# Feed-forward prologue: four early gate blocks instead of three, a small pool shared by the LayerNorm bias and the fourth early tile, and reordered block transposes and sums

A Trainium2 kernel in Tile, reviewed for correctness before it was run.

## The reference

~~~python
import jax, jax.numpy as jnp
from jax import lax
import numpy as np
D_MODEL = 1024
BATCH = 1
SEQ = 1024
DEPTH = 1
HEAD_DIM = 64
N_HEADS = 8
DILATED_GROUPS = ((128, 1), (512, 4), (2048, 16))
N_GROUPS = len(DILATED_GROUPS)
ATTN_WIDTH = N_HEADS * HEAD_DIM
CONV_CHANNELS = 512
CONV_WIDTH = 31
D_FF = -(-8 * D_MODEL // (3 * 256)) * 256
ROPE_THETA = 10000.0
BLOCK = 128
LN_EPS = 1e-5
QKV_COLS = N_GROUPS * 3 * ATTN_WIDTH
IN_COLS = QKV_COLS + 2 * CONV_CHANNELS + 2 * D_MODEL
kernel_name = "hybrid_dilated_attn_conformer_conv_deepnorm"
def layer_norm(x, g, b):
    xf = x.astype(jnp.float32)
    mu = jnp.mean(xf, axis=-1, keepdims=True)
    var = jnp.mean(jnp.square(xf - mu), axis=-1, keepdims=True)
    y = (xf - mu) * lax.rsqrt(var + LN_EPS)
    return (y * g.astype(jnp.float32) + b.astype(jnp.float32)).astype(x.dtype)
def rotary_tables(seq_len):
    inv_freq = 1.0 / (ROPE_THETA ** (jnp.arange(0, HEAD_DIM, 2, dtype=jnp.float32) / HEAD_DIM))
    ang = jnp.arange(seq_len, dtype=jnp.float32)[:, None] * inv_freq[None, :]
    return jnp.cos(ang)[:, None, :], jnp.sin(ang)[:, None, :]
def apply_rotary(x, cos, sin):
    xf = x.astype(jnp.float32)
    x1, x2 = jnp.split(xf, 2, axis=-1)
    return jnp.concatenate([x1 * cos - x2 * sin, x2 * cos + x1 * sin], axis=-1).astype(x.dtype)
def dilated_window_attention(q, k, v, window, dilation):
    B, S, H, Dh = q.shape
    n_keys = window // dilation
    L = S // dilation
    n_blk = -(-L // BLOCK)
    Lp = n_blk * BLOCK
    def by_residue(a):
        return a.reshape(B, L, dilation, H, Dh).transpose(0, 2, 1, 3, 4)
    qb = jnp.pad(by_residue(q), ((0, 0), (0, 0), (0, Lp - L), (0, 0), (0, 0)))
    qb = qb.reshape(B, dilation, n_blk, BLOCK, H, Dh)
    pad_k = ((0, 0), (0, 0), (BLOCK, Lp - L), (0, 0), (0, 0))
    kp = jnp.pad(by_residue(k), pad_k)
    vp = jnp.pad(by_residue(v), pad_k)
    def band(a):
        prev = a[:, :, :Lp].reshape(B, dilation, n_blk, BLOCK, H, Dh)
        cur = a[:, :, BLOCK:].reshape(B, dilation, n_blk, BLOCK, H, Dh)
        return jnp.concatenate([prev, cur], axis=3)
    kb, vb = band(kp), band(vp)
    s = jnp.einsum('brnqhd,brnkhd->brnhqk', qb, kb,
                   preferred_element_type=jnp.float32) * (Dh ** -0.5)
    iq = jnp.arange(BLOCK)[:, None]
    ik = jnp.arange(2 * BLOCK)[None, :]
    dist = iq + BLOCK - ik
    k_pos = jnp.arange(n_blk)[:, None, None] * BLOCK - BLOCK + ik[None]
    mask = (dist >= 0) & (dist <= n_keys) & (k_pos >= 0)
    s = jnp.where(mask[None, None, :, None], s, -jnp.inf)
    m = jnp.max(s, axis=-1, keepdims=True)
    p = jnp.exp(s - m)
    den = jnp.sum(p, axis=-1, keepdims=True)
    o = jnp.einsum('brnhqk,brnkhd->brnqhd', p, vb.astype(jnp.float32))
    o = o / den.transpose(0, 1, 2, 4, 3, 5)
    lse = (m + jnp.log(den))[..., 0].transpose(0, 1, 2, 4, 3)
    o = o.reshape(B, dilation, Lp, H, Dh)[:, :, :L].transpose(0, 2, 1, 3, 4).reshape(B, S, H, Dh)
    lse = lse.reshape(B, dilation, Lp, H)[:, :, :L].transpose(0, 2, 1, 3).reshape(B, S, H)
    return o, lse
def hybrid_mixer(x, w_in, conv_w, conv_b, conv_ln_g, conv_ln_b, w_attn_out, w_conv_out, w_o):
    B, S, _ = x.shape
    h = x @ w_in
    qkv = h[..., :QKV_COLS].reshape(B, S, N_GROUPS, 3, N_HEADS, HEAD_DIM)
    conv_in = h[..., QKV_COLS:QKV_COLS + 2 * CONV_CHANNELS]
    gates = jax.nn.sigmoid(h[..., QKV_COLS + 2 * CONV_CHANNELS:].astype(jnp.float32)).astype(x.dtype)
    g_attn, g_conv = jnp.split(gates, 2, axis=-1)
    cos, sin = rotary_tables(S)
    outs, lses = [], []
    for g, (window, dilation) in enumerate(DILATED_GROUPS):
        q = apply_rotary(qkv[:, :, g, 0], cos, sin)
        k = apply_rotary(qkv[:, :, g, 1], cos, sin)
        o, lse = dilated_window_attention(q, k, qkv[:, :, g, 2], window, dilation)
        outs.append(o)
        lses.append(lse)
    wts = jax.nn.softmax(jnp.stack(lses, axis=0), axis=0)
    o = jnp.sum(wts[..., None] * jnp.stack(outs, axis=0), axis=0).astype(x.dtype)
    y_attn = o.reshape(B, S, ATTN_WIDTH) @ w_attn_out
    a, b = jnp.split(conv_in, 2, axis=-1)
    u = a * jax.nn.sigmoid(b)
    u = lax.conv_general_dilated(u, conv_w[:, None, :].astype(u.dtype), window_strides=(1,),
                                 padding=[(CONV_WIDTH - 1, 0)],
                                 dimension_numbers=('NWC', 'WIO', 'NWC'),
                                 feature_group_count=CONV_CHANNELS) + conv_b
    u = jax.nn.silu(layer_norm(u, conv_ln_g, conv_ln_b))
    y_conv = u @ w_conv_out
    merged = g_attn * y_attn + g_conv * y_conv
    return merged @ w_o
def swiglu_ffn(x, w_gate, w_up, w_down):
    return (jax.nn.silu(x @ w_gate) * (x @ w_up)) @ w_down
def setup_inputs(seed: int = 0) -> dict:
    key = jax.random.key(seed)
    ks = jax.random.split(key, 17)
    f32 = jnp.float32
    beta = (8 * DEPTH) ** -0.25
    nrm = lambda k, shape, scale: jax.random.normal(k, shape, f32) * scale
    return {
        "x": jax.random.normal(ks[0], (BATCH, SEQ, D_MODEL), f32),
        "w_in": nrm(ks[1], (DEPTH, D_MODEL, IN_COLS), D_MODEL ** -0.5),
        "conv_w": nrm(ks[2], (DEPTH, CONV_WIDTH, CONV_CHANNELS), CONV_WIDTH ** -0.5),
        "conv_b": nrm(ks[3], (DEPTH, CONV_CHANNELS), 0.02),
        "conv_ln_g": 1.0 + nrm(ks[4], (DEPTH, CONV_CHANNELS), 0.05),
        "conv_ln_b": nrm(ks[5], (DEPTH, CONV_CHANNELS), 0.02),
        "w_attn_out": nrm(ks[6], (DEPTH, ATTN_WIDTH, D_MODEL), ATTN_WIDTH ** -0.5),
        "w_conv_out": nrm(ks[7], (DEPTH, CONV_CHANNELS, D_MODEL), CONV_CHANNELS ** -0.5),
        "w_o": nrm(ks[8], (DEPTH, D_MODEL, D_MODEL), beta * D_MODEL ** -0.5),
        "ln1_g": 1.0 + nrm(ks[9], (DEPTH, D_MODEL), 0.05),
        "ln1_b": nrm(ks[10], (DEPTH, D_MODEL), 0.02),
        "w_ffn_gate": nrm(ks[11], (DEPTH, D_MODEL, D_FF), D_MODEL ** -0.5),
        "w_ffn_up": nrm(ks[12], (DEPTH, D_MODEL, D_FF), D_MODEL ** -0.5),
        "w_ffn_down": nrm(ks[13], (DEPTH, D_FF, D_MODEL), beta * D_FF ** -0.5),
        "ln2_g": 1.0 + nrm(ks[14], (DEPTH, D_MODEL), 0.05),
        "ln2_b": nrm(ks[15], (DEPTH, D_MODEL), 0.02),
    }
def reference(x, w_in, conv_w, conv_b, conv_ln_g, conv_ln_b, w_attn_out, w_conv_out, w_o,
              ln1_g, ln1_b, w_ffn_gate, w_ffn_up, w_ffn_down, ln2_g, ln2_b):
    alpha = (2 * DEPTH) ** 0.25
    for l in range(DEPTH):
        mix = hybrid_mixer(x, w_in[l], conv_w[l], conv_b[l], conv_ln_g[l], conv_ln_b[l],
                           w_attn_out[l], w_conv_out[l], w_o[l])
        x = layer_norm(alpha * x + mix, ln1_g[l], ln1_b[l])
        ff = swiglu_ffn(x, w_ffn_gate[l], w_ffn_up[l], w_ffn_down[l])
        x = layer_norm(alpha * x + ff, ln2_g[l], ln2_b[l])
    return x
_drawn_inputs = setup_inputs
def setup_inputs(seed=0):
    import zlib
    import numpy as np
    out = dict(_drawn_inputs(seed))
    spreads = {}
    factors = {'conv_b': 8.0, 'conv_ln_g': 5.715, 'conv_ln_b': 8.0, 'ln1_b': 2.806, 'ln2_b': 2.869}
    for name, (base, spread) in spreads.items():
        noise = np.random.default_rng([zlib.crc32(name.encode()), seed]).standard_normal(out[name].shape)
        drawn = base * np.exp(spread * noise) if base else spread * noise
        out[name] = __import__('jax').numpy.asarray(drawn.astype(out[name].dtype))
    for name, factor in factors.items():
        out[name] = (out[name] * factor).astype(out[name].dtype)
    return out
~~~

## The kernel before

This version passed the check below.

Parts that the change does not touch are left out, as marked.

~~~python
from collections import deque
from contextlib import ExitStack
import numpy as np
import concourse.bass as bass
import concourse.tile as tile
from concourse import mybir
from concourse._compat import with_exitstack
F32 = mybir.dt.float32
F32R = mybir.dt.float32r
AF = mybir.ActivationFunctionType
ALU = mybir.AluOpType
PSUM = bass.MemoryType.PSUM
DRAM = bass.MemoryType.DRAM
P = 128
WBUFS = 5
S = 1024
D = 1024
HALF = 512
NFF = 22
NEARLY = 3
NK = 11
FFN_ORDER = [k + NK * c for k in range(NK) for c in range(2)]
TAPS = 31
LN_EPS = 1e-5
ALPHA = 2.0 ** 0.25
NEG = -2.0e38
BIG = 3.0e38
PHASE1 = (
    [("conv", 0), ("V", 0)] + [("P", 0, p) for p in range(4)]
    + [("conv", 1), ("V", 1)] + [("P", 1, p) for p in range(4)]
    + [("conv", 2), ("V", 2), ("P", 2, 0), ("conv", 3)] + [("P", 2, p) for p in range(1, 4)]
)
@with_exitstack
def hybrid_layer(ctx: ExitStack, tc, wst, xT, xr, cosT, sinT, mask2, mask1, identc, convp, lnrows, out):
    nc = tc.nc
    pe, act, dve, sp = nc.tensor, nc.scalar, nc.vector, nc.sync
    consts = ctx.enter_context(tc.tile_pool(name="consts", bufs=1))
    xpool = ctx.enter_context(tc.tile_pool(name="xpool", bufs=2))
    wraw = ctx.enter_context(tc.tile_pool(name="wraw", bufs=3))
    wsplit = ctx.enter_context(tc.tile_pool(name="wsplit", bufs=WBUFS))
    stage = ctx.enter_context(tc.tile_pool(name="stage", bufs=3))
    psum = ctx.enter_context(tc.tile_pool(name="psum", bufs=1, space=PSUM))
    dram = ctx.enter_context(tc.tile_pool(name="dram", bufs=1, space=DRAM))
    pvd = [dram.tile([HALF, S], F32, name=f"pvd{g}") for g in range(3)]
    vd = [None] + [dram.tile([S, HALF], F32, name=f"vd{g}") for g in (1, 2)]
    std = [dram.tile([S, 16], F32, name=f"std{g}") for g in range(2)]
    ctd = dram.tile([24, S], F32, name="ctd")
    cvd = [dram.tile([P, S], F32, name=f"cvd{c}") for c in range(4)]
    yd = [dram.tile([P, D], F32, name=f"yd{i}") for i in range(8)]
    hd = {n: [dram.tile([P, HALF], F32, name=f"hd{n}_{k}") for k in range(NK)]
          for n in ("A11", "A12", "A22", "S1", "S2", "S3", "S4")}
    twd = [dram.tile([P, D], F32, name=f"twd{k}") for k in range(NFF)]
    gd = [[dram.tile([P, S], F32, name=f"gd{a}_{d}") for d in range(8)] for a in range(2)]
    def split(src, hi, lo):
        act.activation(hi, src, AF.Copy)
        dve.tensor_sub(lo, src, hi.bitcast(F32))
    state = {"raw": 0, "split": 0, "due": 0.0}
    raws = {}
    splits = {}
    unit_pool = [lambda u: wraw]
    n_units = wst.shape[0] - NFF
    def fetch(upto):
        while state["raw"] < min(upto, n_units):
            u = state["raw"]
            t = unit_pool[0](u).tile([P, 1024], F32, tag="raw", name="raw")
            state["load"] = sp.dma_start(t, wst[u]).ins
            raws[u] = t
            state["raw"] += 1
    def prepare(upto):
        while state["split"] < min(upto, n_units):
            u = state["split"]
            fetch(u + 1)
            hi = wsplit.tile([P, 1024], F32R, tag="wh", name="wh")
            lo = wsplit.tile([P, 1024], F32R, tag="wl", name="wl")
            split(raws.pop(u), hi, lo)
            splits[u] = (hi, lo)
            state["split"] += 1
            fetch(u + 4)
    taken = [0]
    def take(live=1, ahead=2):
        ahead = min(ahead, WBUFS - live)
        u = taken[0]
        taken[0] += 1
        prepare(u + 1 + ahead)
        return splits.pop(u)
    def take_into(w):
        u = taken[0]
        assert state["split"] == u
        taken[0] += 1
        fetch(u + 1)
        split(raws.pop(u), *w)
        state["split"] += 1
        fetch(u + 4)
        return w
    def as_cols(w):
        return tuple(t.rearrange("p (k m) -> p k m", m=P) for t in w)
    def as_rows(w):
        return tuple(t.rearrange("p (k n) -> p k n", n=HALF) for t in w)
    env = {}
    deferred = []
    background = deque()
    pending = deque()
    waiting = []
    pipe = [None, None, None]
    tick = [False]
    mm_tags = [["mm0", "mm1", "mm2"]]
    mm_next = [0]
    def mm_tile():
        tags = mm_tags[0]
        t = tags[mm_next[0] % len(tags)]
        mm_next[0] += 1
        return psum.tile([P, HALF], F32, tag=t, name=t)
    def pump():
        busy = pending or any(p is not None for p in pipe)
        state["due"] += 1.0 if "m2" in env else 0.7 if busy else 1.5
        tick[0] = not tick[0]
        if busy and tick[0]:
# ... lines 118 to 120 left out
            if done is not None:
                att_pv(done)
            new = pending.popleft() if pending else None
            if new is not None:
                att_s(new)
# ... lines 126 to 157 left out
    ident = consts.tile([P, P], F32, name="ident")
    cp = consts.tile([P, 4, TAPS + 3], F32, name="cp")
    m2t = consts.tile([P, 256], F32, name="m2t")
    eps = consts.tile([P, 1], F32, name="eps")
    dve.memset(eps, LN_EPS)
    m1t = consts.tile([P, 64], F32, name="m1t")
    st = consts.tile([P, 3, 8, 2, 8], F32, name="st")
    stp = consts.tile([P, 2, 8, 2, 8], F32, name="stp")
    def x_tiles():
        return (xpool.tile([P, 8, HALF], F32R, tag="xh", name="xh"),
                xpool.tile([P, 8, HALF], F32R, tag="xl", name="xl"))
    X = []
# ... lines 170 to 177 left out
    def new_raw():
        return wraw.tile([P, 1024], F32, tag="raw", name="raw")
    def new_stage():
        return stage.tile([P, 1024], F32, tag="sp", name="rawx")
    def start():
        X.append(x_tiles())
        raw = [new_raw(), new_raw()]
        ws = [(wsplit.tile([P, 1024], F32R, tag="wh", name="wh"),
               wsplit.tile([P, 1024], F32R, tag="wl", name="wl")) for _ in range(2)]
# ... lines 187 to 205 left out
    warm = psum.tile([P, P], F32, tag="pv", name="pv")
# ... lines 207 to 219 left out
    a1 = p1.enter_context(tc.tile_pool(name="a1", bufs=1, reuse_waits="tile"))
    a2 = p1.enter_context(tc.tile_pool(name="a2", bufs=2, reuse_waits="tile"))
    a4 = p1.enter_context(tc.tile_pool(name="a4", bufs=4, reuse_waits="tile"))
    a8 = p1.enter_context(tc.tile_pool(name="a8", bufs=8, reuse_waits="tile"))
    cosF = a1.tile([P, S], F32, name="cosF")
    sinF = a1.tile([P, S], F32, name="sinF")
# ... lines 226 to 233 left out
    def natural_split(t, g):
        if g == 0:
            return t
        r = 4 if g == 1 else 16
        return t.rearrange("p (l r) -> p l r", r=r)
    def project_cols(w, h):
# ... lines 240 to 253 left out
    V = {}
    def values(g):
        ws = [as_rows(take(n)) for n in range(1, 5)]
        for i in range(8):
# ... lines 258 to 263 left out
            if g == 0:
                vt = a8.tile([P, HALF], F32, tag="v", name="v")
                V[0, i] = vt
                act.activation(vt, ps, AF.Copy)
            else:
                vt = a2.tile([P, HALF], F32, tag="out", name="vs")
# ... lines 270 to 274 left out
    def reload_values(g):
        for i in range(8):
            vt = a8.tile([P, HALF], F32, tag="v", name="v")
            V[g, i] = vt
            if g == 1:
                src = vd[1].rearrange("(h l r) c -> h r l c", h=2, r=4)
                sp.dma_start(vt, src[i // 4, i % 4])
            else:
                src = vd[2].rearrange("(l i r) (o c) -> i o l r c", i=8, r=2, o=2)
                for o in range(2):
                    sp.dma_start(vt[o * 64:o * 64 + 64, :].rearrange("l (r c) -> l r c", r=2), src[i, o])
    def rope(ps, g, h, put):
        sw = a2.tile([P, HALF], F32, tag="sw", name="sw")
        tcs = a2.tile([P, HALF], F32, tag="tcs", name="tcs")
# ... lines 289 to 298 left out
    def qk_tile():
        return a8.tile([P, S], F32, tag="qk", name="qk")
# ... lines 301 to 311 left out
    def softmax(u, i, hh, s, pt, msk):
        g, hd = u["g"], 2 * u["p"] + hh
        keep = st[:, 0, i] if g == 0 else stp[:, g - 1, i]
        mneg, den = keep[:, 0, hd:hd + 1], keep[:, 1, hd:hd + 1]
        dve.tensor_tensor_reduce(out=pt, in0=s, in1=msk, scale=-0.125, scalar=BIG,
                                 op0=ALU.add, op1=ALU.min, accum_out=mneg)
        act.activation(pt, pt, AF.Exp, bias=mneg, scale=-1.0, accum_out=den)
    def att_s(u):
        g, q, k = u["g"], u["q"], u["k"]
        two = (u["i"], u["i"] + 1)
        u["pt"] = [a4.tile([P, 2, 256], F32, tag="pt", name="pt") for _ in two]
        ss = [psum.tile([P, 2, 256], F32, tag="s%d" % hh, name="s%d" % hh) for hh in range(2)]
# ... lines 324 to 335 left out
        def keys(t, i):
            if g == 0:
                return t[:, max(i - 1, 0) * P:max(i - 1, 0) * P + 256]
            return t.rearrange("p (h x) -> p h x", h=2)[:, :, (i % 4) * P:(i % 4 + 1) * P]
        u["nb"] = [2 if i >= (1, 4)[g] else 1 for i in two]
        for n, i in enumerate(two):
            for hh in range(2):
# ... lines 343 to 351 left out
    def att_t(u):
        u["pT"] = []
        if u["g"] == 2:
            tp = psum.tile([P, 4, P], F32, tag="t0", name="t0")
            for n in range(2):
                pe.transpose(tp[:, n, :], u["pt"][n][:, 0, 0:P], ident)
            pT = a4.tile([P, 4, P], F32, tag="pT", name="pT")
# ... lines 359 to 361 left out
        for n, nb in enumerate(u["nb"]):
            tp = psum.tile([P, 4, P], F32, tag="t%d" % n, name="t%d" % n)
# ... lines 364 to 366 left out
            pT = a4.tile([P, 4, P], F32, tag="pT", name="pT")
# ... lines 368 to 370 left out
    def att_pv(u):
        g, p, i0 = u["g"], u["p"], u["i"]
        pv2 = psum.tile([P, 2, P], F32, tag="pv", name="pv")
        for n in range(2):
# ... lines 375 to 384 left out
            nb = u["nb"][n]
            keys = [i] if nb == 1 else [i - (1, 4)[g], i]
            for kb in range(nb):
                for hh in range(2):
# ... lines 389 to 391 left out
        if g == 2:
            if i0 == 0:
                pvs[0] = stage.tile([P, S], F32, tag="sp", name="pvs2")
# ... lines 395 to 400 left out
        if i0 % 4 == 0:
            pvs[0] = a2.tile([P, HALF], F32, tag="out", name="pvs")
# ... lines 403 to 407 left out
    def conv(c):
        wb, wa = as_cols(take(1)), as_cols(take(2))
        u = a1.tile([P, S + 32], F32, tag="u", name="u")
        dve.memset(u[:, 0:TAPS - 1], 0.0)
        for h in range(2):
            if c == 0 and h == 0:
                pb, pa = project_two(wb, wa, h)
            else:
                pb, pa = project_cols(wb, h), None
            sg = a2.tile([P, HALF], F32, tag="tcs", name="sg")
# ... lines 418 to 424 left out
    def taps(c, u):
        acc = stage.tile([P, S], F32, tag="sp", name="acc")
# ... lines 427 to 434 left out
    for item in PHASE1:
# ... lines 436 to 439 left out
        elif item[0] == "V":
            values(item[1])
        else:
            pair(item[1], item[2])
    p2 = ExitStack()
    def gate(a, d):
        w = as_cols(take())
        t = stage.tile([P, S], F32, tag="sp", name="gt")
# ... lines 448 to 452 left out
    def m2(dt=F32):
        return env["m2"].tile([P, HALF], dt, tag="m2", name="m2")
    def mix():
# ... lines 456 to 465 left out
        yield
        e1 = env["s1"]
        mx = e1.tile([P, 8, 8], F32, name="mx")
        ce = e1.tile([P, 8, 3, 8], F32, name="ce")
        z = e1.tile([P, 8, 8], F32, name="z")
        zt = e1.tile([P, 8, 8], F32, name="zt")
# ... lines 472 to 485 left out
        ct = stage.tile([P, S], F32, tag="sp", name="ct")
        for b in range(2):
            tp = psum.tile([P, 4, P], F32, tag="t%d" % b, name="t%d" % b)
# ... lines 489 to 494 left out
    def mix_outputs(h):
# ... lines 496 to 510 left out
        for p in range(4):
            cbs, pvt = nxt
            for g in range(3):
                pv = pvt[g]
                if g:
                    pv = pv.rearrange("p (r l) -> p l r", r=4 if g == 1 else 16)
                cbv = natural_split(cbs[g], g)
                dve.tensor_mul(cbv, cbv, pv)
# ... lines 519 to 525 left out
    def rsqrt_of(v, sd, r, t):
        dve.reciprocal(r, sd)
        if r.shape[-1] == 1:
            dve.scalar_tensor_tensor(t, r, v, r, op0=ALU.mult, op1=ALU.mult)
        else:
            dve.tensor_mul(t, r, r)
            dve.tensor_mul(t, t, v)
        dve.tensor_scalar(t, t, -0.5, 1.5, op0=ALU.mult, op1=ALU.add)
        dve.tensor_mul(r, r, t)
    def conv_norm(h):
        ones = env["ones"]
        def mean_over_channels(ps, src):
            hi, lo = m2(F32R), m2(F32R)
            split(src, hi, lo)
            pe.matmul(ps, ones, hi, start=True, stop=False)
            pe.matmul(ps, ones, lo, start=False, stop=True)
        zh, zl = env["z"]
        cols = slice(h * HALF, (h + 1) * HALF)
        zs = []
        for c in range(4):
            t = m2()
            sp.dma_start(t, cvd[c][:, cols])
            zs.append(t)
        yield
        yield
        s, q = m2(), m2()
        dve.tensor_add(s, zs[0], zs[1])
        dve.tensor_add(s, s, zs[2])
        dve.tensor_add(s, s, zs[3])
        yield
        mean = psum.tile([P, HALF], F32, tag="s0", name="s0")
        mean_over_channels(mean, s)
        yield
        for c in range(4):
            dve.tensor_sub(zs[c], zs[c], mean)
            if c == 0:
                act.activation(s, zs[c], AF.Square)
            else:
                act.activation(q, zs[c], AF.Square)
                dve.tensor_add(s, s, q)
        yield
        var = psum.tile([P, HALF], F32, tag="s1", name="s1")
        mean_over_channels(var, s)
        yield
        t = m2()
        dve.tensor_scalar(s, var, LN_EPS, None, op0=ALU.add)
        act.activation(q, s, AF.Sqrt)
        rsqrt_of(s, q, q, t)
        yield
        for c in range(4):
            dve.tensor_mul(zs[c], zs[c], q)
            dve.tensor_scalar(zs[c], zs[c], cp[:, c, TAPS + 1:TAPS + 2], cp[:, c, TAPS + 2:TAPS + 3],
                              op0=ALU.mult, op1=ALU.add)
            act.activation(t, zs[c], AF.Sigmoid)
            dve.tensor_mul(zs[c], zs[c], t)
            split(zs[c], zh[:, c, cols], zl[:, c, cols])
            yield
    opened = False
    for d in range(8):
        for a in range(2):
            gate(a, d)
            busy = pending or waiting or any(x is not None for x in pipe) or background
            if not opened and not busy:
                opened = True
                p1.close()
                q1 = p2.enter_context(tc.tile_pool(name="q1", bufs=1, reuse_waits="tile"))
                env["m2"] = p2.enter_context(tc.tile_pool(name="m2p", bufs=12, reuse_waits="tile"))
                env["s1"] = q1
                env["o"] = (q1.tile([P, 4, S], F32R, name="oh"), q1.tile([P, 4, S], F32R, name="ol"))
                env["z"] = (q1.tile([P, 4, S], F32R, name="zh"), q1.tile([P, 4, S], F32R, name="zl"))
                env["ones"] = q1.tile([P, P], F32R, name="ones")
                one = m2()
                dve.memset(one[:, :P], 1.0 / HALF)
                act.activation(env["ones"], one[:, :P], AF.Copy)
                background.extend([mix(), conv_norm(0), mix_outputs(0), conv_norm(1), mix_outputs(1)])
    assert opened
    while background:
        pump()
    while deferred:
        pump()
    oh, ol = env["o"]
    zh, zl = env["z"]
    M = [x_tiles(), x_tiles()]
    steps = [(d, h) for d in range(8) for h in range(2)]
    gts = {}
    def load_gates(n):
        if n < len(steps):
            d, h = steps[n]
            ga, gc = m2(), m2()
            cols = slice(h * HALF, (h + 1) * HALF)
            sp.dma_start(ga, gd[0][d][:, cols])
            sp.dma_start(gc, gd[1][d][:, cols])
            gts[n] = (ga, gc)
    load_gates(0)
    load_gates(1)
    mm_tags[0] = ["mm0", "mm1", "mm2", "s0", "s1"]
    for n, (d, h) in enumerate(steps):
        if h == 0:
            w = as_cols(take(1, 7 - d))
        cols = slice(h * HALF, (h + 1) * HALF)
        ga, gc = gts.pop(n)
        for b, (gt, (uh, ul)) in enumerate(((ga, (oh, ol)), (gc, (zh, zl)))):
            ps = mm_tile()
            terms = []
            for k in range(4):
                kk = 4 * b + k
                terms += three((w[0][:, kk, :], w[1][:, kk, :]), (uh[:, k, cols], ul[:, k, cols]))
            group(ps, terms, pieces=1)
            dve.tensor_mul(gt, gt, ps)
        dve.tensor_add(ga, ga, gc)
        split(ga, M[h][0][:, d, :], M[h][1][:, d, :])
        load_gates(n + 2)
    p2.close()
    xs = ctx.enter_context(tc.tile_pool(name="xs", bufs=1, reuse_waits="tile"))
    s24 = (xs.tile([P, 8, HALF], F32R, name="s24h"), xs.tile([P, 8, HALF], F32R, name="s24l"))
    a22 = (xs.tile([P, 4, HALF], F32R, name="a22h"), xs.tile([P, 4, HALF], F32R, name="a22l"))
    p3 = ExitStack()
    y8 = p3.enter_context(tc.tile_pool(name="y8", bufs=8, reuse_waits="tile"))
    f1 = p3.enter_context(tc.tile_pool(name="f1", bufs=1, reuse_waits="tile"))
    Y = []
    for i in range(8):
        y = y8.tile([P, D], F32, tag="y", name="y")
        sp.dma_start(y, xr[i * P:(i + 1) * P, :])
        Y.append(y)
    def ln_rows(j, g, b):
        sp.dma_start(g, lnrows[2 * j:2 * j + 1, :].partition_broadcast(P))
        sp.dma_start(b, lnrows[2 * j + 1:2 * j + 2, :].partition_broadcast(P))
    def layer_norm(y, bs, mv, sc, g, b, width=D, emit=None):
        dve.bn_aggr(mv, bs)
        mu, var = mv[:, 0:1], mv[:, 1:2]
        v, sd, r, t = (sc[:, n:n + 1] for n in range(4))
        act.activation(sd, var, AF.Sqrt, bias=eps)
        dve.tensor_scalar(v, var, LN_EPS, None, op0=ALU.add)
        rsqrt_of(v, sd, r, t)
        for c in range(D // width):
            cs = slice(c * width, (c + 1) * width)
            dve.scalar_tensor_tensor(y[:, cs], y[:, cs], mu, g[:, cs], op0=ALU.subtract, op1=ALU.mult)
            dve.scalar_tensor_tensor(y[:, cs], y[:, cs], r, b[:, cs], op0=ALU.mult, op1=ALU.add)
            if emit:
                emit(cs)
    tb = [0]
    def blocks_in(src, o, hi, lo, tags=("t0", "t1")):
        tag = tags[tb[0] % len(tags)]
        tb[0] += 1
        tp = psum.tile([P, 4, P], F32, tag=tag, name=tag)
        for j in range(4):
            pe.transpose(tp[:, j, :], src[:, j * P:(j + 1) * P], ident)
        cols = slice(o * P, (o + 1) * P)
        act.activation(hi[:, :, cols], tp, AF.Copy)
        dve.tensor_sub(lo[:, :, cols], tp, hi[:, :, cols].bitcast(F32))
    LEFT, RIGHT = slice(0, HALF), slice(HALF, D)
    def halves(w):
        return tuple(tuple(t[:, 4 * b:4 * b + 4, :] for t in w) for b in range(2))
    def combine(o, eng):
        u, v = Y[o], Y[o + 4]
        eng.tensor_add(v[:, RIGHT], v[:, RIGHT], v[:, LEFT])
        eng.tensor_sub(v[:, LEFT], u[:, LEFT], v[:, LEFT])
        eng.tensor_sub(u[:, LEFT], v[:, RIGHT], u[:, LEFT])
        eng.tensor_sub(u[:, RIGHT], u[:, RIGHT], u[:, LEFT])
    lng, lnb = f1.tile([P, D], F32, name="lng"), f1.tile([P, D], F32, name="lnb")
    ln_rows(0, lng, lnb)
    bs8 = f1.tile([P, 8, 2, 6], F32, name="bs8")
    mv8 = f1.tile([P, 8, 2], F32, name="mv8")
    sc8 = f1.tile([P, 8, 4], F32, name="sc8")
    mm_tags[0] = ["mm0", "mm1", "mm2", "s0", "s1", "pv"]
    wo = [as_rows(take(WBUFS)) for _ in range(4)]
    flat24 = [t.rearrange("p k n -> p (k n)") for t in s24]
    wo += [as_rows(take_into(tuple(t[:, j * 1024:(j + 1) * 1024] for t in flat24))) for j in range(4)]
    for i in range(8):
        h, o = divmod(i, 4)
        cs = slice(o * P, (o + 1) * P)
        for c in range(2):
            ps = mm_tile()
            terms = []
            for k in range(8):
                w = wo[4 * c + k // 2]
                terms += three((M[h][0][:, k, cs], M[h][1][:, k, cs]), (w[0][:, k % 2, :], w[1][:, k % 2, :]))
            group(ps, terms, pieces=1)
            yc = Y[i][:, c * HALF:(c + 1) * HALF]
            dve.scalar_tensor_tensor(yc, yc, ALPHA, ps, op0=ALU.mult, op1=ALU.add)
            dve.bn_stats(bs8[:, i, c, :], yc)
        layer_norm(Y[i], bs8[:, i], mv8[:, i], sc8[:, i], lng, lnb)
        sp.dma_start(yd[i], Y[i])
        if i == 3:
            x12 = x_tiles()
            A11, A12 = halves(x12)
        if i >= 4:
            blocks_in(Y[i - 4][:, LEFT], i - 4, *A11)
            blocks_in(Y[i - 4][:, RIGHT], i - 4, *A12)
        if i >= 5:
            blocks_in(Y[i - 1][:, RIGHT], i - 5, *a22)
            combine(i - 5, nc.gpsimd)
        if i == 5:
            prepare(taken[0] + 1)
    x31 = x_tiles()
    S3, S1 = halves(x31)
    S2, S4 = halves(s24)
    sums_tags = ("t0", "t1", "pv", "s1")
    def sums_in(o):
        blocks_in(Y[o][:, LEFT], o, *S2, tags=sums_tags)
        blocks_in(Y[o + 4][:, LEFT], o, *S3, tags=sums_tags)
        blocks_in(Y[o + 4][:, RIGHT], o, *S1, tags=sums_tags)
        blocks_in(Y[o][:, RIGHT], o, *S4, tags=sums_tags)
    first_pair = taken[0] + NEARLY
    def raw_unit():
        u = taken[0]
        taken[0] += 1
        state["split"] = taken[0]
        fetch(u + 1)
        return raws.pop(u)
    def slot():
        return (wsplit.tile([P, 1024], F32R, tag="wh", name="wh"),
                wsplit.tile([P, 1024], F32R, tag="wl", name="wl"))
    def slot_halves(w):
        return halves(as_cols(w))
    class Weights:
        def first(self, whole=True):
            self.g = raw_unit()
            if whole:
                w = slot()
                split(self.g, *w)
                self.B11, self.B21 = slot_halves(w)
        def second(self):
            self.u = raw_unit()
            g, u = self.g, self.u
            dve.tensor_sub(u[:, LEFT], u[:, RIGHT], u[:, LEFT])
            dve.tensor_add(g[:, LEFT], u[:, LEFT], g[:, LEFT])
        def third(self):
            g = self.g
            dve.tensor_sub(g[:, RIGHT], g[:, RIGHT], g[:, LEFT])
            w = slot()
            split(g, *w)
            self.T2, self.T4 = slot_halves(w)
        def fourth(self):
            w = slot()
            split(self.u[:, RIGHT], *(t[:, RIGHT] for t in w))
            self.B22 = slot_halves(w)[1]
        def fifth(self):
            g, u = self.g, self.u
            dve.tensor_sub(u[:, RIGHT], u[:, RIGHT], g[:, LEFT])
            w = slot()
            split(u, *w)
            self.T3, self.T1 = slot_halves(w)
            fetch(taken[0] + 4)
    def product(ps, w, x, start=True, stop=True):
        n = 0
        for k in range(4):
            for a, b in three((w[0][:, k, :], w[1][:, k, :]), (x[0][:, k, :], x[1][:, k, :])):
                pe.matmul(ps, a, b, start=start and n == 0, stop=stop and n == 11,
                          skip_group_check=True)
                n += 1
    def bank(tag):
        return psum.tile([P, HALF], F32, tag=tag, name=tag)
    early = []
    eb = []
    ews = []
    for n in range(NEARLY):
        w = slot_halves(take(n + 1, NEARLY - 1 - n))
        ews.append(w)
    for n in range(NEARLY):
        t = stage.tile([P, S], F32, tag="sp", name="early")
        early.append((t[:, LEFT], t[:, RIGHT]))
        ps = bank("mm%d" % n)
        eb.append(ps)
        product(ps, ews[n][0], A11, stop=False)
        act.activation(early[n][0], ps, AF.Copy)
        sums_in(n)
    W = Weights()
    W.first(False)
    W.second()
    W.third()
    W.fourth()
    for n in range(NEARLY):
        product(eb[n], ews[n][1], A12, start=False)
        act.activation(early[n][1], eb[n], AF.Silu)
        if n == 0:
            W.fifth()
    blocks_in(Y[7][:, RIGHT], 3, *a22, tags=sums_tags)
    combine(3, dve)
    sums_in(3)
    p3.close()
    p4 = ExitStack()
    gt6 = p4.enter_context(tc.tile_pool(name="gt6", bufs=6, reuse_waits="tile"))
    h4 = p4.enter_context(tc.tile_pool(name="h4", bufs=4, reuse_waits="tile"))
    up2 = p4.enter_context(tc.tile_pool(name="up2", bufs=2, reuse_waits="tile"))
    unit_pool[0] = lambda u: up2 if u >= first_pair and (u - first_pair) % 2 else wraw
    def half_tile():
        return gt6.tile([P, HALF], F32, tag="t", name="t")
    def row_tile():
        return h4.tile([P, S], F32, tag="h", name="h")
    def spill_sums(k, u, v):
        for name, src in (("S2", u[:, LEFT]), ("S3", u[:, RIGHT]), ("S4", v[:, LEFT]), ("S1", v[:, RIGHT])):
            sp.dma_start(hd[name][k], src)
    def down_sums(k, u, v):
        eng = nc.gpsimd
        eng.tensor_add(v[:, RIGHT], v[:, RIGHT], u[:, RIGHT])
        eng.tensor_sub(u[:, RIGHT], u[:, LEFT], u[:, RIGHT])
        eng.tensor_sub(u[:, LEFT], v[:, RIGHT], u[:, LEFT])
        eng.tensor_sub(v[:, LEFT], v[:, LEFT], u[:, LEFT])
        after.append(lambda: spill_sums(k, u, v))
    def down_weights(k, e):
        t = stage.tile([P, 4, 256], F32, tag="sp", name="tw")
        cols = slice(e * 256, (e + 1) * 256)
        def rows(src, n):
            return src[n].rearrange("p (c x) -> p c x", c=2)[:, :, cols]
        sp.dma_start(t[:, 0:2], rows(wst, n_units + k))
        sp.dma_start(t[:, 2:4], rows(wst, n_units + NK + k))
        b11, b12, b21, b22 = (t[:, n] for n in range(4))
        eng = nc.gpsimd
        eng.tensor_sub(b12, b22, b12)
        eng.tensor_add(b11, b12, b11)
        eng.tensor_sub(b21, b21, b11)
        eng.tensor_sub(b22, b22, b11)
        def spill():
            sp.dma_start(rows(twd, k), t[:, 0:2])
            sp.dma_start(rows(twd, NK + k), t[:, 2:4])
        after.append(spill)
    chunks = deque((k, e) for k in range(NK) for e in range(2))
    DOWN = [("P1", "A11", (0, 0), 0, True), ("P6", "S2", (2, 0), 1, True), ("P7", "S3", (2, 1), 0, True),
            ("P5", "S1", (3, 1), 1, True), ("P4", "A22", (3, 0), 0, False), ("P2", "A12", (1, 0), 0, True),
            ("P3", "S4", (1, 1), 1, False)]
    kept = ([tuple(t[:, 2 * n:2 * n + 2].rearrange("p k n -> p (k n)") for t in s24) for n in range(4)]
            + [tuple(t[:, 2 * n:2 * n + 2].rearrange("p k n -> p (k n)") for t in a22) for n in range(2)])
    seq = []
    for j in range(len(DOWN)):
        for k in range(NK):
            if (j, k) not in seq:
                seq.append((j, k))
            n = j * NK + k
            if n >= 3 * NK and n % 5 == 0 and (n - 3 * NK) // 5 < len(kept):
                seq.append((len(DOWN) - 1, (n - 3 * NK) // 5))
    draw, dsplit = {}, {}
    dpos = [0, 0]
    def load_upto(n):
        while dpos[0] < min(n, len(seq)):
            j, k = seq[dpos[0]]
            _, a, (kind, half), _, _ = DOWN[j]
            t = row_tile() if dpos[0] % 7 < 4 else wraw.tile([P, S], F32, tag="raw", name="raw")
            cols = slice(half * HALF, (half + 1) * HALF)
            b = wst[n_units + kind * NK + k] if kind < 2 else twd[(kind - 2) * NK + k]
            sp.dma_start(t[:, LEFT], hd[a][k])
            sp.dma_start(t[:, RIGHT], b[:, cols])
            draw[j, k] = t
            dpos[0] += 1
    def split_upto(key, ahead):
        upto = min(seq.index(key) + 1 + ahead, len(seq))
        while dpos[1] < upto:
            j, k = seq[dpos[1]]
            load_upto(dpos[1] + 1)
            w = kept[k] if j == len(DOWN) - 1 and k < len(kept) else slot()
            split(draw.pop((j, k)), *w)
            dsplit[j, k] = w
            dpos[1] += 1
            load_upto(dpos[1] + 5)
    def start_down():
        split_upto((0, 0), 1)
    after = []
    hrows = []
    sets = (("mm0", "mm1", "mm2", "s0"), ("s1", "pv", "t0", "t1"))
    for f in range(NFF):
        last = f == NFF - 1
        todo, after = after, []
        with tc.issue_after(state["load"]):
            for fn in todo:
                fn()
            if f >= NEARLY:
                for _ in range(2 if f in (5, 9, 13) else 1):
                    if chunks:
                        down_weights(*chunks.popleft())
        V_, W = W, Weights()
        ta, tb_, tc_, td = sets[f % 2]
        nxt = None if last else W
        if f < NEARLY:
            u2, sg1 = early[f]
            if nxt:
                nxt.first(f + 1 >= NEARLY)
        else:
            u2, sg1 = half_tile(), half_tile()
            pa = bank(ta)
            product(pa, V_.B11, A11, stop=False)
            act.activation(u2, pa, AF.Copy)
            if nxt:
                nxt.first(f + 1 >= NEARLY)
        pb = bank(tb_)
        product(pb, V_.T2, S2)
        dve.tensor_add(u2, u2, pb)
        if f >= NEARLY:
            product(pa, V_.B21, A12, start=False)
            act.activation(sg1, pa, AF.Silu)
        u3, sg2 = half_tile(), half_tile()
        pd = bank(td)
        product(pd, V_.T3, S3, stop=False)
        dve.tensor_add(u3, u2, pd)
        if last:
            load_upto(4)
        pc = bank(tc_)
        product(pc, V_.T1, S1, stop=False)
        dve.tensor_add(u3, u3, pc)
        if nxt:
            nxt.second()
        product(pd, V_.T4, a22, start=False)
        dve.tensor_add(sg2, u2, pd)
        act.activation(sg2, sg2, AF.Silu)
        if nxt:
            nxt.third()
        else:
            start_down()
        product(pc, V_.B22, S4, start=False)
        dve.tensor_add(u2, u2, pc)
        ht = row_tile()
        dve.tensor_mul(ht[:, LEFT], sg1, u2)
        dve.tensor_mul(ht[:, RIGHT], sg2, u3)
        k = FFN_ORDER[f] % NK
        if f % 2 == 0:
            sp.dma_start(hd["A11"][k], ht[:, LEFT])
            hrows.append(ht)
        else:
            sp.dma_start(hd["A12"][k], ht[:, LEFT])
            sp.dma_start(hd["A22"][k], ht[:, RIGHT])
            down_sums(k, hrows.pop(), ht)
        if nxt:
            nxt.fourth()
            nxt.fifth()
    for fn in after:
        fn()
    yt = [xpool.tile([P, 4, D], F32, tag="xh", name="xh") for _ in range(2)]
    aux = xpool.tile([P, 4, D], F32, tag="xl", name="xl")
    us = xpool.tile([P, 4, D], F32, tag="xl", name="xl")
# ... lines 954 to 963 left out
    def add_in(i, c, ps):
        y = yv(i, c)
        if i != 3:
            dve.tensor_tensor_reduce(out=y, in0=ps, in1=y, scale=1.0, scalar=0.0, op0=ALU.add,
                                     op1=ALU.add, accum_out=sc2[:, i, c:c + 1])
        else:
            dve.tensor_add(y, y, ps)
            dve.bn_stats(bs2[:, c, :], y)
# ... lines 972 to 986 left out
    def u2(i):
        return us[:, i, LEFT]
    def u3(i):
        return us[:, i, RIGHT]
    def scaled(i, c, u):
        y = yv(i, c)
        dve.scalar_tensor_tensor(y, y, ALPHA, u, op0=ALU.mult, op1=ALU.add)
    def after_product(name, i, ps):
# ... lines 995 to 1008 left out
        elif name == "P2":
            add_in(i, 0, ps)
        else:
            add_in(i, 1, ps)
    def loads():
# ... lines 1014 to 1020 left out
    for j, (name, _, _, sset, first) in enumerate(DOWN):
        if first:
            banks[sset] = [bank(t) for t in sets[sset]]
        last = j == len(DOWN) - 1
        def step(i, k):
            w = dsplit[j, k]
            A = tuple(t[:, i * P:(i + 1) * P] for t in w)
            B = tuple(t[:, HALF:] for t in w)
            for m, (a, b) in enumerate(three(A, B)):
                pe.matmul(banks[sset][i], a, b, start=first and k == 0 and m == 0,
                          stop=k == NK - 1 and m == 2, skip_group_check=True)
        if not last:
            for k in range(NK):
# ... lines 1034 to 1040 left out
                if name == "P2" and k in (1, 3, 5, 7):
                    norm(4 + k // 2)
        else:
            for i in range(4):
                for k in range(NK):
# ... lines 1046 to 1055 left out
def _weight_units(i):
# ... lines 1057 to 1060 left out
    for item in PHASE1:
# ... lines 1062 to 1064 left out
        elif item[0] == "V":
# ... lines 1066 to 1069 left out
            units += [_row_unit(wv, 2 * j * P, 0) for j in range(4)]
        else:
            g, p = item[1:]
            units += [_col_unit(w_in, g * 1536 + p * P), _col_unit(w_in, g * 1536 + 512 + p * P)]
# ... lines 1074 to 1078 left out
    for c in range(2):
        units += [_row_unit(wo, 2 * j * P, c * HALF) for j in range(4)]
    units += [_col_unit(wg, f * P) for f in FFN_ORDER[:NEARLY]]
    for f in FFN_ORDER:
        units += [_col_unit(wg, f * P), _col_unit(wu, f * P)]
# ... lines 1084 to 1096 left out
def kernel(**inputs):
# ... lines 1098 to 1112 left out
    arrays = {k: np.ascontiguousarray(a, dtype=np.float32) for k, a in arrays.items()}
    nc = bacc.Bacc("TRN2", target_bir_lowering=False, num_devices=1, dynamic_dma_scratch_size=512)
    args = [nc.dram_tensor(k, list(a.shape), F32, kind="ExternalInput").ap() for k, a in arrays.items()]
    out = nc.dram_tensor("out", [S, D], F32, kind="ExternalOutput").ap()
# ... lines 1117 to 1121 left out
~~~

## The change

The change raises the number of feed-forward blocks whose gate products run ahead of the main loop from three to four, so that TensorE has more work while the last LayerNorm rows and the Strassen-style sums are still being made. The fourth early tile reuses the space of the first LayerNorm's bias row through a one-slot pool. The transposes into A11 and A12 are pulled forward to trips 4 to 6, and the last combine moves to GpSimd. The first pair's weight preparation goes between the second-half products.

~~~diff
--- before.py
+++ after.py
@@ -16,9 +16,9 @@
 S = 1024
 D = 1024
 HALF = 512
 NFF = 22
-NEARLY = 3
+NEARLY = 4
 NK = 11
 FFN_ORDER = [k + NK * c for k in range(NK) for c in range(2)]
 TAPS = 31
 LN_EPS = 1e-5
@@ -639,8 +639,9 @@
     xs = ctx.enter_context(tc.tile_pool(name="xs", bufs=1, reuse_waits="tile"))
     s24 = (xs.tile([P, 8, HALF], F32R, name="s24h"), xs.tile([P, 8, HALF], F32R, name="s24l"))
     a22 = (xs.tile([P, 4, HALF], F32R, name="a22h"), xs.tile([P, 4, HALF], F32R, name="a22l"))
     p3 = ExitStack()
+    e1 = ctx.enter_context(tc.tile_pool(name="e1", bufs=1, reuse_waits="tile"))
     y8 = p3.enter_context(tc.tile_pool(name="y8", bufs=8, reuse_waits="tile"))
     f1 = p3.enter_context(tc.tile_pool(name="f1", bufs=1, reuse_waits="tile"))
     Y = []
     for i in range(8):
@@ -681,9 +682,9 @@
         eng.tensor_add(v[:, RIGHT], v[:, RIGHT], v[:, LEFT])
         eng.tensor_sub(v[:, LEFT], u[:, LEFT], v[:, LEFT])
         eng.tensor_sub(u[:, LEFT], v[:, RIGHT], u[:, LEFT])
         eng.tensor_sub(u[:, RIGHT], u[:, RIGHT], u[:, LEFT])
-    lng, lnb = f1.tile([P, D], F32, name="lng"), f1.tile([P, D], F32, name="lnb")
+    lng, lnb = f1.tile([P, D], F32, name="lng"), e1.tile([P, D], F32, tag="e", name="lnb")
     ln_rows(0, lng, lnb)
     bs8 = f1.tile([P, 8, 2, 6], F32, name="bs8")
     mv8 = f1.tile([P, 8, 2], F32, name="mv8")
     sc8 = f1.tile([P, 8, 4], F32, name="sc8")
@@ -708,11 +709,11 @@
         sp.dma_start(yd[i], Y[i])
         if i == 3:
             x12 = x_tiles()
             A11, A12 = halves(x12)
-        if i >= 4:
-            blocks_in(Y[i - 4][:, LEFT], i - 4, *A11)
-            blocks_in(Y[i - 4][:, RIGHT], i - 4, *A12)
+        for o in {4: (0, 1), 5: (2,), 6: (3,)}.get(i, ()):
+            blocks_in(Y[o][:, LEFT], o, *A11)
+            blocks_in(Y[o][:, RIGHT], o, *A12)
         if i >= 5:
             blocks_in(Y[i - 1][:, RIGHT], i - 5, *a22)
             combine(i - 5, nc.gpsimd)
         if i == 5:
@@ -781,29 +782,34 @@
     ews = []
     for n in range(NEARLY):
         w = slot_halves(take(n + 1, NEARLY - 1 - n))
         ews.append(w)
+    W = Weights()
     for n in range(NEARLY):
-        t = stage.tile([P, S], F32, tag="sp", name="early")
+        t = e1.tile([P, S], F32, tag="e", name="early") if n == 3 else stage.tile([P, S], F32, tag="sp", name="early")
         early.append((t[:, LEFT], t[:, RIGHT]))
-        ps = bank("mm%d" % n)
+    for n in range(NEARLY):
+        ps = bank(("mm0", "mm1", "mm2", "s0")[n])
         eb.append(ps)
-        product(ps, ews[n][0], A11, stop=False)
+        product(ps, ews[n][0], A11)
         act.activation(early[n][0], ps, AF.Copy)
-        sums_in(n)
-    W = Weights()
-    W.first(False)
-    W.second()
-    W.third()
-    W.fourth()
+        if n < 2:
+            sums_in(n)
+        if n == 2:
+            blocks_in(Y[7][:, RIGHT], 3, *a22, tags=sums_tags)
+            combine(3, nc.gpsimd)
+            sums_in(2)
     for n in range(NEARLY):
         product(eb[n], ews[n][1], A12, start=False)
         act.activation(early[n][1], eb[n], AF.Silu)
         if n == 0:
+            W.first(False)
+            W.second()
+            W.third()
+            W.fourth()
+            sums_in(3)
+        if n == 1:
             W.fifth()
-    blocks_in(Y[7][:, RIGHT], 3, *a22, tags=sums_tags)
-    combine(3, dve)
-    sums_in(3)
     p3.close()
     p4 = ExitStack()
     gt6 = p4.enter_context(tc.tile_pool(name="gt6", bufs=6, reuse_waits="tile"))
     h4 = p4.enter_context(tc.tile_pool(name="h4", bufs=4, reuse_waits="tile"))
~~~

## The check

The check is the build for the chip, then a run in the instruction-level simulator with its race detector on. The run must end, and the outputs must be finite and agree with the reference within bounds. The ways it can end:

A. it passes
B. a data race: two accesses to the same memory (SBUF, PSUM or DRAM) that nothing orders, a PSUM bank conflict among them
C. a semaphore race: a wait that different increments can meet, or an increment or clear that is not ordered with a wait and can change what the wait sees
D. deadlock or hang: instructions wait on each other for ever, whether the build finds the cycle, the simulator stops, or the run times out
E. NaN or inf turns up in an output or on the way
F. wrong values: finite, but they differ from the reference by more than the check allows
G. a read of memory that was never written or still holds another tile's data, or an access out of bounds
H. the build refuses the kernel: no space, an operand or instruction that the hardware rules do not allow, or a check of the builder such as low-precision accumulation
I. the chip stops the program with an error

## The review, before the run

**SBUF space.** The permanent pools take 64 (`xpool`) + 12 (`wraw`) + 40 (`wsplit`) + 12 (`stage`) = 128 KiB, plus about 5 KiB of `consts`. In the LayerNorm phase `lnb` only moves from `f1` to `e1`, so the total is unchanged. In the feed-forward phase `xs` 48 + `e1` 4 + `gt6` 12 + `h4` 16 + `up2` 8 = 88 KiB, about 221 KiB in all. The visible phase-1 pools already need about that much and build. `e1` is opened before `y8` and `f1`, so `p3.close()` unwinds cleanly.

**The "e" slot.** `lnb` is written first and last read in `layer_norm(Y[7], ...)`. `early[3]` is first written by the Copy at n == 3. Nothing that LN needs waits on that Copy, so there is no cycle.

**wsplit slots.** `take(n + 1, NEARLY - 1 - n)` holds four of five slots. `third()` takes the fifth. `fourth()` needs `ews[0]`'s slot, whose last reader `product(eb[0], ews[0][1], A12, start=False)` comes earlier in the code. `fifth()` at n == 1 likewise follows `ews[1]`'s last use.

**wraw.** After the fourth early split, `fetch(u + 4)` leaves g0, u0 and g1 in three slots. That is the same picture as before.

**PSUM.** The early banks are mm0, mm1, mm2 and s0; `sums_tags` uses t0, t1, pv and s1, so they are disjoint. Each early group owns a full bank, so its clearing start cannot harm another group. Closing with the default `stop` and continuing with `start=False` is safe on a chip: the PSUM page of the Trainium skill reports no observable effect of the last flag. The P7-to-P4 continuation in `DOWN` already does the same.

**A11/A12 order.** Blocks 0 and 1 are read at i = 4, block 2 at i = 5, block 3 at i = 6. `combine(0)`, `(1)`, `(2)` run at i = 5, 6, 7, and `combine(3)` runs after the last a22 block. Every transpose precedes the combine that overwrites its rows, and `sums_in(3)` follows `combine(3)`.

**Loop use of early.** `pa` and `B21` are touched only under `f >= NEARLY`, and `nxt.first(f + 1 >= NEARLY)` gives f = 4 its B11. `_weight_units` follows `NEARLY`.

**Down-weight chunks: the place that deserves the least trust.** `chunks` holds `NK * 2` = 22 entries. They are popped only under `if f >= NEARLY:` with `range(2 if f in (5, 9, 13) else 1)`.

- With NEARLY = 3: f = 3..21 is 19 trips, plus 3 extra pops, which is 22. This is an exact fit.
- With NEARLY = 4: f = 4..21 is 18 trips, plus 3, which is 21. The tuple (5, 9, 13) was not changed.

The last entry, (10, 1), is never popped. After the loop only `for fn in after: fn()` runs, which spills what was already computed. The guard `if chunks` does not catch a remainder, and no visible line drains one.

Chunk (10, 1) should write columns 256:512 of each half of `twd[10]` and `twd[21]`. Those DRAM bytes stay unwritten.

`load_upto` still reads them: `twd[(kind - 2) * NK + k]` with `cols` covering 512 columns, at k = 10 for P6, P7, P5 and P4. The tile is partly written by chunk (10, 0), so it has dependencies. The build therefore has little reason to object.

In the simulator the missing half is NaN. It goes through the DMA into `draw`, then `split`, then the matmul into the P6 bank. It spreads to every row in those output columns, and the final LayerNorm's row statistics carry it across each row.

The doubt is whether the tool names this as NaN or as a read of unwritten memory. Finite garbage would need DRAM that starts at zero. A pass would need an unseen line that drains `chunks`.

A 5%, B 3%, C 1%, D 5%, E 56%, F 6%, G 21%, H 2%, I 1%

Forecast: E

## The result

The version produced NaN or inf.

~~~text
NonfiniteError: twd10_182 has 32768 nan elements, 50%
~~~

## The repair

A later version passed the same check. Against the failing version:

~~~diff
--- before.py
+++ after.py
@@ -889,19 +889,19 @@
     hrows = []
     sets = (("mm0", "mm1", "mm2", "s0"), ("s1", "pv", "t0", "t1"))
     for f in range(NFF):
         last = f == NFF - 1
         todo, after = after, []
         with tc.issue_after(state["load"]):
             for fn in todo:
                 fn()
             if f >= NEARLY:
-                for _ in range(2 if f in (5, 9, 13) else 1):
+                for _ in range(2 if f in (5, 9, 13, 17) else 1):
                     if chunks:
                         down_weights(*chunks.popleft())
         V_, W = W, Weights()
         ta, tb_, tc_, td = sets[f % 2]
         nxt = None if last else W
         if f < NEARLY:
             u2, sg1 = early[f]
             if nxt:
                 nxt.first(f + 1 >= NEARLY)
~~~

## Why

**Fault.** The change sets `NEARLY = 4` but leaves alone a schedule in the main loop that depends on it. The queue is `chunks = deque((k, e) for k in range(NK) for e in range(2))`, with 11 × 2 = 22 entries. It is popped in one visible place, under `if f >= NEARLY:`, by `for _ in range(2 if f in (5, 9, 13) else 1):`.

With `NEARLY = 3` the popping trips are f = 3 to 21. That is 19 trips plus three extra pops, 22 in all, an exact fit. With `NEARLY = 4` they are f = 4 to 21. That is 18 trips plus three, 21 in all.

The trip f = 21 pops entry 20, which is (10, 0). Entry 21, which is (10, 1), stays in the queue. After the loop `for fn in after:` runs only spills already appended, and `if chunks` guards against popping too often, not against a remainder.

**From the missing pop to the message.** `down_weights(k, e)` spills to `rows(twd, k)`, which views the row as `"p (c x) -> p c x", c=2` and takes 256 columns of each half. For (10, 1) these are columns 256:512 and 768:1024 of `twd[10]`, and the same columns of `twd[21]`. They are never written, so the simulator holds NaN there. Chunk (10, 0) wrote the other columns, so `twd[10]` is a half-written tile.

The reader is `load_upto`: `b = wst[n_units + kind * NK + k] if kind < 2 else twd[(kind - 2) * NK + k]`, then `sp.dma_start(t[:, RIGHT], b[:, cols])`. In the order of `seq`, the first product that needs `twd[10]` is P6, with `(2, 0)` and k = 10. It reads columns 0:512.

That source is 128 × 512 = 65,536 elements, and the unwritten part is 128 × 256 = 32,768, which is 50%. The message has the same numbers: "twd10_182 has 32768 nan elements, 50%". The full tile has 131,072 elements, of which 32,768 would be only 25%. The tool therefore fits a check of the bytes read by one half-row load.

P7's load of columns 512:1024 would give the same counts. The message does not separate the two; only the order of `seq` puts P6 first. `twd[21]`, read by P5 and P4, has the same hole, and the run stopped before reporting it.

**Repair.** The one changed line makes the tuple `(5, 9, 13, 17)`. Pops become 18 + 4 = 22, so (10, 1) is popped at f = 21. Its spill is appended to `after` and run by the loop behind the main loop.

In the code this comes before the load of `twd[10]`: that load is entry 21 of `seq`, and the last trip's `load_upto(4)` and `start_down()` reach only the first few entries. This cures the fault, because the bytes are now computed and written. It does not merely quiet the check.

The `e1` pool, the earlier transposes into `A11` and `A12`, the fourth early bank, the default `stop` of the first early products and the move of `combine(3)` to GpSimd are all unchanged in the repaired version, which passed. They have no part in this failure.

The repair keeps the hand-tuned tuple, so a larger value of `NEARLY` would leave a remainder again; with a smaller one, `if chunks` absorbs the surplus pops. A drain of `chunks` between the main loop and the closing `for fn in after:`, so that its spills still run, or an `assert not chunks`, would guard against that (not run).

## On a chip

Yes: by the code, P6, P7, P5 and P4 would multiply by whatever those DRAM bytes held at k = 10, giving wrong values with nothing to raise an error. What the bytes would hold on a chip is not shown, so finite garbage is as possible as NaN.

## The review in hindsight

The forecast was right in cause and letter. The deciding step was counting the pops against the queue, "18 trips, plus 3, which is 21", and then asking whether any line drains the remainder. The review also named the chunk, the columns and the four products that read them.

One part went beyond what the run shows. The review followed the NaN through `split`, the matmul and the final LayerNorm, but the tool reported it already on `twd10`, at the stage of the DRAM read, so none of the later path was seen.

The 21% on a read of unwritten memory reflected real doubt over how the tool would name a half-written DRAM tile. The run settles it for this case: it is reported as NaN.

## What to carry to other kernels

When a constant bounds a loop or gates a branch, search for every hand-written schedule that depends on it and count its total again. Here 19 + 3 matched 22 entries, and 18 + 3 did not. A guard such as `if chunks` hides too many pops and does nothing about too few, so look for a line that drains the queue or asserts that it is empty. In a NaN message, compare the element count and percentage with the shapes of the reads: 32,768 at 50% pointed to a 128 × 512 load with one 256-column piece never written.
